# Attention kernel: input loads for the last two heads of a trip moved into an If/Else at the end of the loop body, with finer load pieces and finer exp pieces for the final heads

A Trainium2 kernel in Tile, reviewed for correctness before it was run.

## The reference

~~~python
import numpy as np
def setup_inputs():
    batch, n_heads, seq, head_dim = 8, 12, 1024, 64
    return {
        "scores": np.random.randn(batch, n_heads, seq, seq).astype(np.float32),
        "v": np.random.randn(batch, n_heads, seq, head_dim).astype(np.float32),
    }
def reference(scores: np.ndarray, v: np.ndarray) -> np.ndarray:
    scores_max = np.max(scores, axis=-1, keepdims=True)
    attn = np.exp(scores - scores_max)
    attn = attn / (np.sum(attn, axis=-1, keepdims=True) + 1e-8)
    return np.matmul(attn, v).astype(np.float32)
import numpy as _np_drawn
_drawn = setup_inputs
def setup_inputs():
    _np_drawn.random.seed(267646402)
    return _drawn()
~~~

## The kernel before

This version passed the check below.

~~~python
from contextlib import ExitStack
import concourse.bass as bass
import concourse.tile as tile
from concourse import bass_utils, mybir
from concourse.masks import make_identity
from concourse._compat import with_exitstack
FP32 = mybir.dt.float32
FP16 = mybir.dt.float16
EXP = mybir.ActivationFunctionType.Exp
@with_exitstack
def kernel_body(
    ctx: ExitStack,
    tc: tile.TileContext,
    scores: bass.AP,
    v: bass.AP,
    out: bass.AP,
):
    nc = tc.nc
    P = 128
    B, H, SQ, SK = scores.shape
    Bv, Hv, SKv, D = v.shape
    assert (B, H, SK) == (Bv, Hv, SKv)
    BH = B * H
    assert SQ % P == 0 and SK % P == 0
    R = SQ // P
    C = SK // P
    M = D + 1
    EB = 2
    G = 4
    LAG = 2
    AHEAD = 4
    sc_bh = scores.rearrange("b h (p r) j -> (b h) p r j", p=P)
    v_bh = v.rearrange("b h (p c) d -> (b h) p c d", p=P)
    out_bh = out.rearrange("b h (p r) d -> (b h) p r d", p=P)
    const_pool = ctx.enter_context(tc.tile_pool(name="const", bufs=1))
    sb_pool = ctx.enter_context(tc.tile_pool(name="sbpool", bufs=1))
    ps_pool = ctx.enter_context(tc.tile_pool(name="pspool", bufs=1, space=bass.MemoryType.PSUM))
    ident32 = const_pool.tile([P, P], FP32, name="ident32")
    make_identity(nc, ident32)
    ident16 = const_pool.tile([P, P], FP16, name="ident16")
    nc.vector.tensor_copy(out=ident16[:], in_=ident32[:])
    vones_bufs = []
    for k in range(AHEAD):
        vo = const_pool.tile([P, C, M], FP16, name=f"vones{k}")
        nc.vector.memset(vo[:, :, D : D + 1], 1.0)
        vones_bufs.append(vo)
    def buffers(pool, count, shape, dtype, name):
        return [pool.tile(shape, dtype, name=f"{name}{k}") for k in range(count)]
    s_bufs = buffers(sb_pool, AHEAD, [P, R, SK], FP32, "s_nat")
    v_bufs = buffers(sb_pool, AHEAD, [P, C, D], FP32, "v_sb")
    p_bufs = buffers(sb_pool, 8, [P, EB, SK], FP16, "p_nat")
    pt_bufs = buffers(sb_pool, 4, [P, SK], FP16, "pt")
    out_bufs = buffers(sb_pool, 4, [P, R, D], FP32, "out_sb")
    rc_bufs = buffers(sb_pool, 4, [P, G, 1], FP32, "recip")
    psT_bufs = buffers(ps_pool, 4, [P, SK], FP16, "psT")
    psO_bufs = buffers(ps_pool, 4, [P, G, M], FP32, "psO")
    turn = {}
    def take(bufs):
        k = turn.get(id(bufs), 0)
        turn[id(bufs)] = k + 1
        return bufs[k % len(bufs)]
    pending = []
    queued = []
    def queue(dma):
        if queued:
            tc.add_manual_dep(
                dma.ins,
                queued[-1].ins.name,
                mybir.DependencyInfo(mybir.DependencyClass.NoSync, mybir.DependencyReason.DATA),
                reason="queue order",
            )
        queued.append(dma)
    def one(bh, n):
        return bh[bass.ds(n, 1)].rearrange("o p r d -> (o p) r d")
    def finish(u):
        n, r, pt, st = u
        g = r % G
        if g == 0:
            st["psO"] = take(psO_bufs)
        psO = st["psO"]
        for c in range(C):
            nc.tensor.matmul(
                out=psO[:, g, :],
                lhsT=pt[:, c * P : (c + 1) * P],
                rhs=st["vones"][:, c, :],
                start=(c == 0),
                stop=(c == C - 1),
            )
        if g == G - 1:
            if r == G - 1:
                st["out_sb"] = take(out_bufs)
            recip = take(rc_bufs)
            nc.vector.reciprocal(out=recip[:], in_=psO[:, :, D : D + 1])
            nc.vector.tensor_tensor(
                out=st["out_sb"][:, r - G + 1 : r + 1, :],
                in0=psO[:, :, 0:D],
                in1=recip[:].to_broadcast([P, G, D]),
                op=mybir.AluOpType.mult,
            )
        if r == R - 1:
            dma = nc.sync.dma_start(out=one(out_bh, n), in_=st["out_sb"][:])
            for other in stores:
                apart(dma, other)
                apart(other, dma)
            apart(dma, dma)
            stores.append(dma)
            queue(dma)
    stores = []
    def apart(dma, other):
        tc.declare_no_dep(
            dma.ins, other.ins, across_iterations=True, reason="stores of two heads are disjoint"
        )
    def load(k, n, step=R, **cond):
        queue(nc.sync.dma_start(out=v_bufs[k][:], in_=one(v_bh, n), **cond))
        for r in range(0, R, step):
            queue(
                nc.sync.dma_start(
                    out=s_bufs[k][:, r : r + step, :],
                    in_=one(sc_bh, n)[:, r : r + step, :],
                    **cond,
                )
            )
    def load_next(k, n0):
        n = (n0 + (AHEAD + k)) % BH
        load(k, n, R if k < AHEAD - 1 else R // 2, cond=n0 < BH - AHEAD)
    def heads(n0):
        for k in range(AHEAD):
            nc.gpsimd.tensor_copy(out=vones_bufs[k][:, :, 0:D], in_=v_bufs[k][:])
            st = dict(vones=vones_bufs[k])
            for r in range(R):
                if r % EB == 0:
                    p_nat = take(p_bufs)
                    nc.scalar.activation(
                        out=p_nat[:], in_=s_bufs[k][:, r : r + EB, :], func=EXP
                    )
                p_row = p_nat[:, r % EB, :].rearrange("p (q c) -> p c q", c=C)
                psT = take(psT_bufs)
                for c in range(C):
                    nc.tensor.transpose(
                        out=psT[:, c * P : (c + 1) * P],
                        in_=p_row[:, c, :],
                        identity=ident16[:],
                    )
                pt = take(pt_bufs)
                nc.vector.tensor_copy(out=pt[:], in_=psT[:])
                if r == R - 1:
                    load_next(k, n0)
                pending.append((n0 + k, r, pt, st))
                if len(pending) > LAG:
                    finish(pending.pop(0))
        while pending:
            finish(pending.pop(0))
    assert BH % AHEAD == 0 and BH >= 2 * AHEAD
    for k in range(AHEAD):
        load(k, k)
    with tc.For_i(0, BH, AHEAD, iteration_sync="reg_based") as n0:
        queued.clear()
        heads(n0)
_INS = ['scores', 'v']
_OUTS = [((8, 12, 1024, 64), 'float32')]
def kernel(**inputs):
    import numpy as _np
    import concourse.bacc as _bacc
    import concourse.tile as _tile
    from concourse import mybir as _mybir
    from concourse.bass_utils import run_bass_kernel_spmd as _run
    nc = _bacc.Bacc("TRN2", target_bir_lowering=False, num_devices=1)
    arrays, args = {}, []
    for name in _INS:
        a = _np.ascontiguousarray(inputs[name])
        if a.dtype.kind in "iu":
            a = a.astype(_np.int64)
        arrays[f"in_{name}_dram"] = a
        args.append(nc.dram_tensor(f"in_{name}_dram", a.shape, _mybir.dt.from_np(a.dtype), kind="ExternalInput").ap())
    for i, (shape, dtype) in enumerate(_OUTS):
        dt = _mybir.dt.from_np(_np.dtype(dtype))
        args.append(nc.dram_tensor(f"out_{i}_dram", shape, dt, kind="ExternalOutput").ap())
    with _tile.TileContext(nc) as tc:
        kernel_body(tc, *args)
    r = _run(nc, [arrays], core_ids=[0])
    got = tuple(r.results[0][f"out_{i}_dram"] for i in range(len(_OUTS)))
    return got[0]
~~~

## The change

The change shortens the tail of the kernel, where the last heads wait for whole-head or half-head loads before exp can start. In the trip before the last, heads 94 and 95 are fetched in smaller pieces (4+4 rows and 2+2+2+1+1 rows), and in every earlier trip the heads for the same two buffers are fetched whole. Because the piece sizes depend on the trip, the loads for the last two buffers sit in an If/Else at the end of the body. The exp of the last two rows of the fourth head is split into single rows, so that it can follow the one-row loads.

~~~diff
--- before.py
+++ after.py
@@ -109,31 +109,45 @@
     def apart(dma, other):
         tc.declare_no_dep(
             dma.ins, other.ins, across_iterations=True, reason="stores of two heads are disjoint"
         )
-    def load(k, n, step=R, **cond):
+    def load(k, n, parts=(R,), **cond):
         queue(nc.sync.dma_start(out=v_bufs[k][:], in_=one(v_bh, n), **cond))
-        for r in range(0, R, step):
+        r = 0
+        for rows in parts:
             queue(
                 nc.sync.dma_start(
-                    out=s_bufs[k][:, r : r + step, :],
-                    in_=one(sc_bh, n)[:, r : r + step, :],
+                    out=s_bufs[k][:, r : r + rows, :],
+                    in_=one(sc_bh, n)[:, r : r + rows, :],
                     **cond,
                 )
             )
+            r += rows
     def load_next(k, n0):
-        n = (n0 + (AHEAD + k)) % BH
-        load(k, n, R if k < AHEAD - 1 else R // 2, cond=n0 < BH - AHEAD)
+        if k < AHEAD - 2:
+            load(k, (n0 + (AHEAD + k)) % BH, cond=n0 < BH - AHEAD)
+    def load_last(n0):
+        ks = range(AHEAD - 2, AHEAD)
+        with tc.If(n0 == BH - 2 * AHEAD) as cmp:
+            for k, parts in zip(ks, ((4, 4), (2, 2, 2, 1, 1))):
+                load(k, (n0 + (AHEAD + k)) % BH, parts)
+        with cmp.Else():
+            for k in ks:
+                load(k, (n0 + (AHEAD + k)) % BH, cond=n0 < BH - AHEAD)
     def heads(n0):
         for k in range(AHEAD):
             nc.gpsimd.tensor_copy(out=vones_bufs[k][:, :, 0:D], in_=v_bufs[k][:])
             st = dict(vones=vones_bufs[k])
             for r in range(R):
                 if r % EB == 0:
                     p_nat = take(p_bufs)
-                    nc.scalar.activation(
-                        out=p_nat[:], in_=s_bufs[k][:, r : r + EB, :], func=EXP
-                    )
+                    rows = 1 if k == AHEAD - 1 and r == R - EB else EB
+                    for g in range(0, EB, rows):
+                        nc.scalar.activation(
+                            out=p_nat[:, g : g + rows, :],
+                            in_=s_bufs[k][:, r + g : r + g + rows, :],
+                            func=EXP,
+                        )
                 p_row = p_nat[:, r % EB, :].rearrange("p (q c) -> p c q", c=C)
                 psT = take(psT_bufs)
                 for c in range(C):
                     nc.tensor.transpose(
@@ -149,8 +163,9 @@
                 if len(pending) > LAG:
                     finish(pending.pop(0))
         while pending:
             finish(pending.pop(0))
+        load_last(n0)
     assert BH % AHEAD == 0 and BH >= 2 * AHEAD
     for k in range(AHEAD):
         load(k, k)
     with tc.For_i(0, BH, AHEAD, iteration_sync="reg_based") as n0:
~~~

## The check

The check is the build for the chip, then a run in the instruction-level simulator with its race detector on. The run must end, and the outputs must be finite and agree with the reference within bounds. The ways it can end:

A. it passes
B. a data race: two accesses to the same memory (SBUF, PSUM or DRAM) that nothing orders, a PSUM bank conflict among them
C. a semaphore race: a wait that different increments can meet, or an increment or clear that is not ordered with a wait and can change what the wait sees
D. deadlock or hang: instructions wait on each other for ever, whether the build finds the cycle, the simulator stops, or the run times out
E. NaN or inf turns up in an output or on the way
F. wrong values: finite, but they differ from the reference by more than the check allows
G. a read of memory that was never written or still holds another tile's data, or an access out of bounds
H. the build refuses the kernel: no space, an operand or instruction that the hardware rules do not allow, or a check of the builder such as low-precision accumulation
I. the chip stops the program with an error

## The review, before the run

**Indices and trips.** BH = 96 and AHEAD = 4, so n0 runs 0, 4, ..., 92. `n0 == BH - 2 * AHEAD` holds only at 88, where `(n0 + (AHEAD + k)) % BH` gives 94 and 95 for k = 2 and 3. Those are the heads that trip 92 uses. Trips 0 to 84 take the Else with a true `cond`. Trip 92 takes the Else with a false one, and the modulo keeps its address in bounds. `load_next` now serves k = 0 and 1, so each buffer is loaded exactly once per trip. R = 8, and (4,4), (2,2,2,1,1) and the default `(R,)` each sum to 8, so no row is left unwritten or written twice.

**s_bufs[2..3] and v_bufs[2..3].** The writers are the prologue, the If loads and the Else loads. The readers are `nc.scalar.activation` and `nc.gpsimd.tensor_copy`. The loads are traced after every reader of the trip, so Tile sees write-after-read on ACT and Pool. The next trip's readers see a loop-carried read-after-write. Having differently sized writers of one buffer is not new. The passing version already loaded `s_nat3` whole in the prologue and in two halves in the loop.

**Queue order.** The chain is load 0, store 0, load 1, store 1, store 2, store 3, then the branch loads. Every edge points backwards in trace order, so the edges form no cycle. None of these DMAs waits for work of a later trip. Heads 0 and 1 of the next trip are issued before the branch, so ACT can start without it. No wait cycle appears.

**The branch, the place deserving the least trust.** The If issues (1+2)+(1+5) = 9 DMAs and the Else issues 4. Semaphore values must therefore be made equal at the join, and `iteration_sync="reg_based"` needs a fixed count per trip.

The Trainium skill's DMA page says that a count shared by two DMAs in flight can be met by the wrong one. A compensating increment placed beside an unfinished store could in principle do that. The kernel writes no semaphores itself, so Tile does this balancing, and supporting If with an Else implies that it does so.

`queue` also links the first Else load to the last If load, and the first If load to a store in the body. These edges are NoSync, so they should emit no wait on a DMA that never ran. The If is also traced before the Else. A refusal of edges across blocks remains possible, since `queued.clear()` shows that the author avoids an edge into the prologue.

**Condition.** `==` on the loop value needs the same expression support as the `<` already used for `cond`. The loads in the If carry no `cond`, which is right because the branch already decides.

**p_nat.** For k = 3 and r = 6, `rows` is 1, so two activations write `[:, 0:1, :]` and `[:, 1:2, :]` from rows 6 and 7. Both are traced before the transposes that read them. Together they cover the tile, so no stale or unwritten half remains. Shapes match on both sides. Elsewhere `rows = EB` gives one activation, as before.

**PSUM.** psT is 1024 × 2 B = one bank, times four. psO is 4 × 65 × 4 B = 1040 B, one bank each, times four. That makes eight banks, unchanged. Each group in psO ends before the next `start`, which suits the bank-wide clear described on the Trainium skill's PSUM page.

**SBUF.** s_nat takes 128 KiB, p_nat 32 KiB, and v, pt and out 8 KiB each. With the constants this is about 189 KiB per partition, unchanged and inside the usable space.

**Numerics.** Arithmetic and dtypes are unchanged. Exp of normal draws stays in the hundreds, far below the FP16 limit.

**Output stores.** `declare_no_dep` still covers only stores to disjoint heads. The new loads read only inputs in DRAM, so they cannot conflict with those stores.

The remaining doubt is how the builder treats an uneven If/Else and its cross-branch edges inside this loop mode. No line of the kernel shows a fault there.

Chances: A 68%, B 6%, C 5%, D 8%, E 0.5%, F 3%, G 1.5%, H 7.5%, I 0.5%.

Forecast: A

## The result

The version deadlocked.

~~~text
DeadlockException: Deadlock detected!
  line 193, in kernel: with _tile.TileContext(nc) as tc:
~~~

## The repair

A later version passed the same check. Against the failing version:

~~~diff
--- before.py
+++ after.py
@@ -128,9 +128,11 @@
     def load_last(n0):
         ks = range(AHEAD - 2, AHEAD)
         with tc.If(n0 == BH - 2 * AHEAD) as cmp:
+            queued.clear()
             for k, parts in zip(ks, ((4, 4), (2, 2, 2, 1, 1))):
                 load(k, (n0 + (AHEAD + k)) % BH, parts)
         with cmp.Else():
+            queued.clear()
             for k in ks:
                 load(k, (n0 + (AHEAD + k)) % BH, cond=n0 < BH - AHEAD)
     def heads(n0):
~~~

## Which parts matter

Each of these was run through the same check:

- only the part of the repair at lines 131 to 131 (from `for k, parts in zip(ks, ((4, 4), (2, 2, 2, 1, 1))):`) of the failing version: deadlocked, as before
- only the part of the repair at lines 134 to 134 (from `for k in ks:`) of the failing version: passed the check

## Why

**The edge.** `queue` chains every DMA to the one traced before it: `tc.add_manual_dep(dma.ins, queued[-1].ins.name, ...)`. `queued` is cleared only at the start of the loop body, so the chain runs straight through the two arms of `load_last`.

Trace order around the arms is as follows:

1. The last output store of the body comes first, put there by `finish`.
2. The If arm follows with (1+2)+(1+5) = 9 loads. Its last one fills row 7 of `s_bufs[3]`.
3. The Else arm follows with 4 loads. Its first one fills `v_bufs[2]`.

When that first Else load is queued, `queued[-1]` is the ninth If load. The holder is therefore the earlier instruction in code order, the last DMA of the If arm. The waiter is the later one, the first DMA of the Else arm. The waiter is told to be ordered behind a DMA in the arm that is not taken whenever the Else is taken.

**How the message comes about.** Instructions are scheduled when the `TileContext` is left, and the message names that line: `with _tile.TileContext(nc) as tc:`. No run-time semaphore value or trip count has a part in it, because the stop comes at build time. `NoSync` removes the runtime wait only. The edge remains an ordering demand on the scheduler.

The likely reading is that an instruction of one arm is never counted as done for the other arm. The first Else load then never becomes ready, and the three loads chained behind it stay with it. The message does not print the stuck instructions, so this inner step is inferred.

**What the runs decide.** The `queued.clear()` in the Else arm alone passed. That line removes exactly one edge: the other three Else loads still chain to each other, and no DMA is queued after the Else in the body. So that edge is necessary for the deadlock.

The `queued.clear()` in the If arm alone deadlocked as before. It removes only the edge from the first If load back to the last body store and leaves the Else-to-If edge in place. With the Else clear alone, that store edge is still present and the build passes. An edge from inside an arm back to an earlier DMA of the body is therefore harmless here.

**Cure or silence.** The Else line is a cure. The two arms never both run in one trip, so an order between their DMAs means nothing. The clear also breaks the chain from the Else loads through the If arm to the last body store; the chain asked only for a scheduling order, and the check passes without it. Data dependencies on `s_bufs` and `v_bufs` do not come from `queue` and are untouched. The If line is not needed for this check.

**What does not deadlock without that edge.** These all stand unchanged in the version that passes with the Else clear alone:

- the uneven counts of 9 and 4 DMAs in the arms
- the piece sizes `((4, 4), (2, 2, 2, 1, 1))`
- the `cond` on the Else loads
- the single-row activations
- the move of the loads to the end of the body

**Not settled.** The evidence does not show how the scheduler represents the two arms. It does not show whether any edge between arms would deadlock or only one in this direction. It also does not show whether an edge from the body to the prologue would, which the existing `queued.clear()` before `heads(n0)` avoids (not run).

## On a chip

No program reaches a chip, because the build stops while the `TileContext` is being closed; this rests on the tool message. The offending edge is marked `NoSync` in the code, so it asks for scheduling order rather than a semaphore wait. Nothing shown says what a program built with it would do.

## The review in hindsight

The review found the right edge: "`queue` also links the first Else load to the last If load". It then dismissed it: "These edges are NoSync, so they should emit no wait on a DMA that never ran. The If is also traced before the Else."

That step assumed that an edge without a semaphore can only harm at run time, and that pointing backwards in trace order is enough. But `add_manual_dep` exists to constrain the scheduler, and `reason="queue order"` says so. The question to ask was whether the scheduler can satisfy the edge when its source lies in the exclusive arm. The same gap is in "Every edge points backwards in trace order, so the edges form no cycle": it is right that the listed edges form no cycle, but that does not show that the scheduler can meet each of them. On the likely reading, a predecessor that never counts as done is enough.

The code gave the hint. `queued` is Python state that survives from the `with tc.If` block into `with cmp.Else():`, while the loop body already resets it at its own entry. The review read that reset as avoiding an edge into the prologue, and concluded only that "A refusal of edges across blocks remains possible".

It gave D 8% and chose A. Its closing doubt named two things, "an uneven If/Else and its cross-branch edges". The uneven counts were not the cause, since the Else clear alone leaves them uneven and passes; one of the cross-branch edges was.

## What to carry to other kernels

When loads that pass through a helper keeping a "previous instruction" are moved into an If/Else, list the edge that crosses from one arm to the other, check that no order the kernel needs for correctness rests on it, and then reset the helper at the start of the Else. A `NoSync` edge still binds the scheduler, so the lack of a runtime wait does not make it harmless. In the runs above, the edge from Else to If deadlocked the build, while an edge from the If arm back to a store earlier in the body did not.
